# A change to a kernel

A Trainium2 kernel in raw Bass. Each change is traced through the code before it is run; then its result is given, and at the end why.

## The inputs

From the reference program:

~~~python
D_MODEL = 1024
BATCH = 1
SEQ = 1024
DEPTH = 2
GRID_W = 64
EPS = 1e-6
A_HEADS = 8
A_HEAD_DIM = D_MODEL // 16
A_WIDTH = A_HEADS * A_HEAD_DIM
CONV_WIDTH = 3
B_GROUPS = 4
B_GROUP_DIM = D_MODEL // 8
B_WIDTH = B_GROUPS * B_GROUP_DIM
EVEN_IN = 4 * A_WIDTH + 2 * B_WIDTH
EVEN_MIX = A_WIDTH + B_WIDTH
HEAD_DIM = 128
N_HEADS = D_MODEL // HEAD_DIM
N_KV_HEADS = N_HEADS // 4
Q_WIDTH = N_HEADS * HEAD_DIM
KV_WIDTH = N_KV_HEADS * HEAD_DIM
ODD_IN = 2 * Q_WIDTH + 2 * KV_WIDTH
ROPE_THETA = 10000.0
Q_BLOCK = 128
N_EVEN = (DEPTH + 1) // 2
N_ODD = DEPTH // 2
DEPTH_2 = 1
D_MIX = 2 * D_MODEL
D_POOL = D_MIX // 2
D_MLSTM = D_MIX - D_POOL
POOL_WINDOWS = (2, 4, 8, 16)
N_POOL_GROUPS = len(POOL_WINDOWS)
POOL_GROUP_DIM = D_POOL // N_POOL_GROUPS
N_HEADS_2 = 4
HEAD_DIM_2 = D_MLSTM // N_HEADS_2
QKV_BLOCK = 4
N_QKV_BLOCKS = D_MLSTM // QKV_BLOCK
CONV_WIDTH_2 = 5
CHUNK = 128
N_DIRS = 2
NEG_INF = -1e30
_drawn_inputs = setup_inputs
def setup_inputs(seed=0):
    out = dict(first_inputs(seed))
    for name, value in second_inputs(seed + 1).items():
        if name != "x":
            out[name + "_2"] = value
    return out
def setup_inputs(seed=0):
    import zlib
    import numpy as np
    out = dict(_drawn_inputs(seed))
    spreads = {}
    factors = {'norm_odd': 8.0, 'q_gain': 8.0, 'k_gain': 8.0, 'conv_b_2': 4.996}
    for name, (base, spread) in spreads.items():
        noise = np.random.default_rng([zlib.crc32(name.encode()), seed]).standard_normal(out[name].shape)
        drawn = base * np.exp(spread * noise) if base else spread * noise
        out[name] = __import__('jax').numpy.asarray(drawn.astype(out[name].dtype))
    for name, factor in factors.items():
        out[name] = (out[name] * factor).astype(out[name].dtype)
    return out
~~~

## The kernel

This version passes the check below. Parts that the changes do not touch are left out, as marked.

~~~python
from contextlib import ExitStack
import numpy as np
import concourse.bass as bass
from concourse import mybir
P = 128
S = 1024
D = 1024
KT = D // P
HALF = 512
EPS = 1e-6
F32 = mybir.dt.float32
F32R = mybir.dt.float32r
ALU = mybir.AluOpType
ACT = mybir.ActivationFunctionType
AX = mybir.AxisListType
AB = 4
RADIX = 8
HEADS, KV_HEADS = 8, 2
GROUP = HEADS // KV_HEADS
QT = S // P
SCORE_SCALE = float(P) ** -0.5
WINDOWS = (2, 4, 8, 16)
PAD = 8
MH = 4
MD = 256
VE = MD + 1
CH = S // P
NDIR = 2
TAPS2 = 5
NEG = -1e30
EVEN_IN, EVEN_OUT, ODD_IN, ODD_OUT, SEC_IN, SEC_OUT = 24, 8, 20, 8, 32, 16
BASE = np.cumsum([0, EVEN_IN, EVEN_OUT, ODD_IN, ODD_OUT, SEC_IN, SEC_OUT]).tolist()
UNITS = BASE[-1]
PARAMS = {}
# ... lines 35 to 40 left out
N_PARAMS = _at
def linker(eng, step):
    count = {}
    def link(instruction, semaphore=None):
        semaphore = step if semaphore is None else semaphore
        instruction.then_inc(semaphore, 1)
        count[id(semaphore)] = count.get(id(semaphore), 0) + 1
        eng.wait_ge(semaphore, count[id(semaphore)])
    def signal(semaphore):
        eng.sem_inc(semaphore, 1)
        count[id(semaphore)] = count.get(id(semaphore), 0) + 1
    return link, signal
def build(nc, x_t, weight_units, channel_params, ident_in, dft_d, dft_s, rope, edge, masks, block_mask,
          qkv_blocks, gate_w, gate_b, pool_w, reset_mask, out):
    ctx = ExitStack()
    with ctx:
        def sem(name):
            return ctx.enter_context(nc.semaphore(name))
        def dram(name, shape):
            return nc.dram_tensor(name, shape, F32).ap()
# ... lines 61 to 70 left out
        at = [-(-nc.sbuf_base // 32) * 32]
        def keep(name, shape, dt=F32):
            tensor = nc.alloc_sbuf_tensor_at(name, shape, dt, offset=at[0])
            size = 4
            for n in shape[1:]:
                size *= n
            at[0] += -(-size // 32) * 32
            assert at[0] <= nc.sbuf_usable_end, name
            return tensor
        par = keep("par", [P, N_PARAMS])
        ident = keep("ident", [P, P])
# ... lines 82 to 86 left out
        gain_both = keep("gain_both", [P, KT])
        w_raw = keep("w_raw", [P, 3, KT * P])
        w_hi = keep("w_hi", [P, 2, KT * P], F32R)
        w_lo = keep("w_lo", [P, 2, KT * P], F32R)
        def col(name, i=0):
            return par[:, PARAMS[name] + i:PARAMS[name] + i + 1]
        op_start = at[0]
        op_hi = keep("op_hi", [P, KT, S], F32R)
        op_lo = keep("op_lo", [P, KT, S], F32R)
        phase_start = at[0]
        xa = keep("xa", [P, KT, S])
        stage_a = keep("stage_a", [P, 2, S])
        sq_a = keep("sq_a", [P, 2, S])
        rstd_a = keep("rstd_a", [P, S])
        acc_a = keep("acc_a", [P, S])
        y_a = keep("y_a", [P, 2, S])
        tab_d = keep("tab_d", [P, 3, 2 * P])
        tab_s = keep("tab_s", [P, 2, RADIX, P])
        spec = keep("spec", [P, RADIX, 2 * P])
        parts = keep("parts", [P, RADIX, P])
        fold = keep("fold", [P, RADIX, P])
# ... lines 108 to 112 left out
        at[0] = phase_start + 4 * KT * S
        stage_y = keep("stage_y", [P, 6, S])
        at[0] = phase_start
# ... lines 116 to 124 left out
        rope_sb = keep("rope_sb", [P, 2, S])
        sz_q = keep("sz_q", [P, 2, S])
        q_raw = keep("q_raw", [P, 2, S])
        sq_b = keep("sq_b", [P, S])
        rstd_b = keep("rstd_b", [P, S])
        y_b = keep("y_b", [P, 2, S])
        stat_b = keep("stat_b", [P, 2, 4])
        at[0] = phase_start
        xc = keep("xc", [P, KT, S])
        stage_c = keep("stage_c", [P, 2, S])
        sq_c = keep("sq_c", [P, 2, S])
        rstd_c = keep("rstd_c", [P, S])
        rstd_g = keep("rstd_g", [P, S])
        acc_c = keep("acc_c", [P, S])
        acc_g = keep("acc_g", [P, S])
        last_g = keep("last_g", [P, S])
        at[0] = phase_start
        u_rows = keep("u_rows", [P, KT, S + 4])
        c_rows = keep("c_rows", [P, KT, S])
# ... lines 144 to 158 left out
        at[0] = op_start
# ... lines 160 to 165 left out
        at[0] = op_start + 4 * S * (2 * KT - 2)
        mz_sb = keep("mz_sb", [P, 2, S])
        assert at[0] <= phase_start
        h_tok = [nc.alloc_sbuf_tensor_at(f"h_tok{h}", [P, CH, MD], F32, offset=phase_start + 8 * h * S)
                 for h in range(MH)]
        at[0] = phase_start + 4 * KT * (2 * S + 4)
# ... lines 172 to 185 left out
        at[0] = y_d_start + 4 * 2 * S
# ... lines 187 to 194 left out
        at[0] = rows_start
        g_rows = keep("g_rows", [32, S])
        at[0] = rows_start
# ... lines 198 to 201 left out
        at[0] = op_start
# ... lines 203 to 209 left out
        pair = [ctx.enter_context(nc.psum_tensor(f"pair{i}", [P, S], F32)) for i in range(2)]
        aux = ctx.enter_context(nc.psum_tensor("aux", [P, 4 * HALF], F32))
# ... lines 212 to 214 left out
        w_loaded = [sem(f"w_loaded{i}") for i in range(3)]
        w_hi_done = sem("w_hi_done")
        w_split = sem("w_split")
        unit_done = sem("unit_done")
        pair_free = [sem(f"pair_free{i}") for i in range(2)]
        x_loaded = [sem(f"x_loaded{i}") for i in range(KT)]
        x_done = sem("x_done")
        sq_ready, stat_done, rstd_ready = sem("sq_ready"), sem("stat_done"), sem("rstd_ready")
        acc_ready, r_stored, r_loaded = sem("acc_ready"), sem("r_stored"), sem("r_loaded")
        hn_ready, hi_ready, op_ready = sem("hn_ready"), sem("hi_ready"), sem("op_ready")
        x_stored = sem("x_stored")
        y_in = [sem(f"y_in{i}") for i in range(KT)]
        y_made = sem("y_made")
        y_stored = [sem(f"y_stored{i}") for i in range(2)]
        dve_step, act_step = sem("dve_step"), sem("act_step")
        bu_ready, parts_ready, fft1_done = sem("bu_ready"), sem("parts_ready"), sem("fft1_done")
        spec_ready, fft2_done = sem("spec_ready"), sem("fft2_done")
        ax_ready, prod_done, szb_ready, sza_ready = sem("ax_ready"), sem("prod_done"), sem("szb_ready"), sem("sza_ready")
        qsq, qstat, qrstd, qr_ready = sem("qsq"), sem("qstat"), sem("qrstd"), sem("qr_ready")
# ... lines 234 to 259 left out
        bn_ready, rh_ready, ln_done, ht_done = sem("bn_ready"), sem("rh_ready"), sem("ln_done"), sem("ht_done")
        mz_in = [sem(f"mz_in{i}") for i in range(2)]
        out_made, out_stored = sem("out_made"), [sem(f"out_stored{i}") for i in range(2)]
        JOBS = BASE[5] + KT
        def job_of(unit):
            return unit if unit < BASE[5] else BASE[5] + (unit - BASE[5]) // 2
        def last_unit(job):
            return job if job < BASE[5] else BASE[5] + 2 * (job - BASE[5]) + 1
        def wait_job(eng, job):
            eng.wait_ge(unit_done, last_unit(job) + 1)
        OP0 = {"even": 0, "y1": KT, "odd": 2 * KT, "y2": 3 * KT, "in": 4 * KT, "y3": 5 * KT}
        UNIT0 = {"even": BASE[0], "y1": BASE[1], "odd": BASE[2], "y2": BASE[3], "in": BASE[4], "y3": BASE[5]}
        Y0 = {"y1": 0, "y2": KT, "y3": 2 * KT}
        Y_DRAM = {"y1": y1_dram, "y2": y2_dram, "y3": y3_dram}
        THROUGH = {"y1": KT - 2, "y2": KT - 1, "y3": 2 * KT - 2}
        STORED = {"y1": (0, 0), "y2": (3, 3), "y3": (7, 6)}
        def stored(layer, n):
            return 16 * (STORED[layer][n % 2] + n // 2 + 1)
        def back(layer, k):
            before = {"y1": 0, "y2": int(k < THROUGH["y1"]),
                      "y3": int(k % KT < THROUGH["y1"]) + int(k % KT < THROUGH["y2"])}[layer]
            return 16 * (before + k // KT + 1)
        def side_bank(h, n):
            if h >= 1:
                return pair[1][:, 0:HALF]
            return (pair[1][:, 0:HALF], pair[1][:, HALF:S], aux[:, 0:HALF], aux[:, HALF:S],
                    pair[0][:, 0:HALF], pair[0][:, HALF:S])[n]
        PREP_AT, SCORES_AT, WEIGHTS_AT, LN_AT, TURN_AT = 0, 8, 9, 2, (11, 13)
        ROWS_AT = 2
        block = ctx.enter_context(nc.Block())
        @block.sync
        def _(sp):
            loaded = [0]
            def weights_to(n):
                for u in range(loaded[0], min(n, UNITS)):
                    if u >= 3:
                        sp.wait_ge(w_split, u - 2)
                    sp.dma_start(w_raw[:, u % 3, :], weight_units[u]).then_inc(w_loaded[u % 3], 16)
                loaded[0] = max(loaded[0], n)
            def store_y(layer, n, buf):
                if n < THROUGH[layer]:
                    sp.wait_ge(y_made, Y0[layer] + n + 1)
                    sp.dma_start(Y_DRAM[layer][n], buf[:, n % 2, :]).then_inc(y_stored[n % 2], 16)
            def load_y(layer, k, buf, slots):
                sp.wait_ge(y_stored[k % 2], stored(layer, k))
                if k >= slots:
                    sp.wait_ge(op_ready, OP0[layer] + k - slots + 1)
                sp.dma_start(buf[:, k % slots, :], Y_DRAM[layer][k]).then_inc(y_in[k % KT], 16)
            for k in range(KT):
                sp.dma_start(xa[:, k, :], x_t[k]).then_inc(x_loaded[k], 16)
                if k == KT // 2:
                    weights_to(1)
            sp.dma_start(par[:, :], channel_params).then_inc(consts, 16)
            weights_to(2)
            sp.dma_start(ident[:, :], ident_in).then_inc(consts, 16)
            sp.dma_start(tab_d[:, :, :], dft_d).then_inc(tables_in, 16)
            sp.dma_start(tab_s[:, :, :, :], dft_s).then_inc(tables_in, 16)
            for j in range(AB):
# ... lines 318 to 320 left out
                if j == 2:
                    sp.wait_ge(op_ready, KT)
                    for k in range(THROUGH["y1"]):
                        load_y("y1", k, stage_y, 6)
            weights_to(BASE[2] + 3)
            for k in range(KT):
                sp.wait_ge(x_done, k + 1)
                sp.dma_start(x1_dram[k], xa[:, k, :]).then_inc(x_stored, 16)
            sp.wait_ge(op_ready, OP0["odd"] + KT)
            sp.wait_ge(x_stored, 16 * KT)
            sp.dma_start(rope_sb[:, :, :], rope).then_inc(rope_in, 16)
            for h in range(HEADS):
                weights_to(min(BASE[2] + 11 + 2 * h, BASE[3] + 3))
                store_y("y2", h, y_b)
                if h == HEADS - 2:
# ... lines 336 to 339 left out
                    for k in range(KT):
                        sp.dma_start(xc[:, k, :], x1_dram[k]).then_inc(x_loaded[k], 16)
            weights_to(BASE[3] + 4)
            sp.wait_ge(op_ready, OP0["y2"] + KT)
            sp.dma_start(blocks_d[:, :, :, :], qkv_blocks[1]).then_inc(consts_d, 16)
            sp.dma_start(bmask_d[:, :], block_mask).then_inc(consts_d, 16)
# ... lines 346 to 348 left out
            for k in range(KT):
                weights_to(BASE[3] + 5 + k)
                sp.wait_ge(x_done, KT + k + 1)
                sp.dma_start(x2_dram[k], xc[:, k, :]).then_inc(x_stored, 16)
            sp.wait_ge(rstd_ready, 4)
            sp.dma_start(r_dram, rstd_c[:, :]).then_inc(r_stored, 16)
# ... lines 355 to 365 left out
            def load_bm(h):
                if h >= 1:
                    sp.wait_ge(wt_made, NDIR * h)
                for d in range(NDIR):
                    sp.dma_start(bm_b[:, d, :], bm_dram[MH * d + h:MH * d + h + 1, :]
                                 .broadcast_to([P, S])).then_inc(bm_loaded, 16)
# ... lines 372 to 408 left out
            def load_mz(h):
                for t in range(2):
                    if h >= 1:
                        sp.wait_ge(y_made, Y0["y3"] + KT + 2 * h + t - 1)
                    sp.dma_start(mz_sb[:, t, :], mz_dram[2 * h + t]).then_inc(mz_in[t], 16)
# ... lines 414 to 429 left out
            for k in range(4, 6):
                load_y("y3", k, xf, KT)
            sp.wait_ge(ht_done, 2 * MH)
            for k in range(6, KT):
                load_y("y3", k, xf, KT)
            for k in range(KT, THROUGH["y3"]):
                load_y("y3", k, xf, KT)
            for k in range(KT):
                sp.wait_ge(op_ready, OP0["y3"] + max(q for q in range(THROUGH["y3"]) if q % KT == k) + 1)
                sp.dma_start(xf[:, k, :], x2_dram[k]).then_inc(x_loaded[k], 16)
            sp.wait_ge(op_ready, OP0["y3"] + 2 * KT)
            sp.wait_ge(r_stored, 16)
            sp.dma_start(rstd_f[:, :], r_dram).then_inc(r_loaded, 16)
# ... lines 443 to 449 left out
        def _(pool):
            def split(u):
                pool.wait_ge(w_loaded[u % 3], 16 * (u // 3 + 1))
                if u >= 2:
                    pool.wait_ge(unit_done, u - 1)
                    pool.wait_ge(w_split, u - 1)
                pool.tensor_copy(w_hi[:, u % 2, :], w_raw[:, u % 3, :]).then_inc(w_hi_done, 1)
                pool.wait_ge(w_hi_done, u + 1)
                pool.tensor_tensor(w_lo[:, u % 2, :], w_raw[:, u % 3, :], w_hi[:, u % 2, :],
                                   ALU.subtract).then_inc(w_split, 1)
            def mask(h):
                pool.wait_ge(bm_loaded, 32 * (h + 1))
                for d in range(NDIR):
                    rows = bm_b[:, d, :].rearrange("p (c s) -> p c s", c=CH)
                    pool.tensor_tensor(rows, rows, mask_sb[:, d, :].unsqueeze(1).broadcast_to([P, CH, P]),
                                       ALU.add).then_inc(bm_ready, 1)
            for u in range(BASE[5]):
                split(u)
            pool.wait_ge(consts_e, 48)
            mask(0)
            for u in range(BASE[5], BASE[5] + 2):
                split(u)
            for h in range(1, MH):
                mask(h)
            for u in range(BASE[5] + 2, UNITS):
                split(u)
        @block.tensor
        def _(pe):
            def unit(u, job, hi, lo, layer, kt0=0, wait_operand=False, first=True, last=True):
                pe.wait_ge(w_split, u + 1)
                if first and job >= 2:
                    pe.wait_ge(pair_free[job % 2], job // 2)
                acc = pair[job % 2]
                for k in range(KT):
                    if wait_operand:
                        pe.wait_ge(op_ready, OP0[layer] + kt0 + k + 1)
                    wh = w_hi[:, u % 2, k * P:(k + 1) * P]
                    wl = w_lo[:, u % 2, k * P:(k + 1) * P]
# ... lines 488 to 494 left out
            def norm_stats(n, acc, last, o, last_ready=None):
# ... lines 496 to 503 left out
                for half in range(2):
                    cols = slice(half * HALF, (half + 1) * HALF)
                    mm = pe.matmul(o[:, cols], ones[:, :], last[:, cols], start=False, stop=True)
                mm.then_inc(stat_done, 1)
            pe.wait_ge(ready0, 3)
            norm_stats(0, acc_a, sq_a[:, (KT - 1) % 2, :], aux[:, 0:S])
# ... lines 510 to 527 left out
            def fft_time(j):
                pe.wait_ge(spec_ready, j + 1)
                for k1 in range(RADIX):
                    o = aux[:, k1 * P:(k1 + 1) * P]
                    pe.matmul(o, spec[:, k1, 0:P], tab_s[:, 0, k1, :], start=True, stop=False)
                    mm = pe.matmul(o, spec[:, k1, P:2 * P], tab_s[:, 1, k1, :], start=False, stop=True)
                mm.then_inc(fft2_done, 1)
            for j in range(AB):
                for i in range(6):
                    u = 6 * j + i
                    unit(u, u, op_hi, op_lo, "even", wait_operand=(u == 0))
                    if i == 1:
                        fft_channels(j)
                    if i == 2:
                        fft_time(j)
            for e in range(KT):
                unit(BASE[1] + e, BASE[1] + e, op_hi, op_lo, "y1", wait_operand=(e == 0))
            norm_stats(1, acc_a, sq_a[:, (KT - 1) % 2, :], aux[:, 0:S])
            def v_transpose(g):
                pe.wait_ge(vt_ready, g + 1)
                if g >= 1:
                    pe.wait_ge(v_ready, g)
                for t in range(QT):
                    mm = pe.transpose(aux[:, 2 * HALF + t * P:2 * HALF + (t + 1) * P],
                                      prob[:, g, t * P:(t + 1) * P], ident[:, :])
                mm.then_inc(vtr_done, 1)
            for g in range(KV_HEADS):
                unit(BASE[2] + 2 * g, BASE[2] + 2 * g, op_hi, op_lo, "odd", wait_operand=(g == 0))
                unit(BASE[2] + 2 * g + 1, BASE[2] + 2 * g + 1, op_hi, op_lo, "odd")
                pe.wait_ge(qsq, g + 1)
# ... lines 558 to 582 left out
            def q_stats(h, c):
                pe.wait_ge(qsq, KV_HEADS + 2 * h + c + 1)
                if h >= 1:
                    pe.wait_ge(bg_free, 6 * h + 2 + c)
                else:
                    pe.wait_ge(qrstd, KV_HEADS)
                pe.matmul(side_bank(h, 2 + c), ones[:, :], sq_b[:, c * HALF:(c + 1) * HALF],
                          start=True, stop=True).then_inc(qstat, 1)
# ... lines 591 to 607 left out
            def turn(t):
                pe.wait_ge(p_ready, t + 1)
                if t >= 1:
                    pe.wait_ge(pt_ready, t)
                else:
                    pe.wait_ge(bg_free, 6)
                for k in range(QT):
                    mm = pe.transpose(pair[0][:, k * P:(k + 1) * P],
                                      prob[:, t % 2, k * P:(k + 1) * P], ident[:, :])
                mm.then_inc(t_done, 1)
            def weigh_values(m):
                pe.wait_ge(pt_ready, 2 * m + 2)
                if m >= 1:
                    pe.wait_ge(yq_done, m)
                g = m // 4 // GROUP
                for k in range(QT):
                    for n, (v, p) in enumerate(((v_hi, pt_hi), (v_hi, pt_lo), (v_lo, pt_hi))):
                        mm = pe.matmul(pair[1][:, HALF:HALF + 2 * P], v[:, g, k, :], p[:, k, :],
                                       start=(k == 0 and n == 0), stop=(k == QT - 1 and n == 2))
                mm.then_inc(pv_done, 1)
# ... lines 628 to 640 left out
            BESIDE = {0: [(0, 0, 0)], 1: [(0, 0, 1)], 2: [(0, 1, 0)], 3: [(0, 1, 1)],
# ... lines 642 to 658 left out
            for e in range(KT):
                unit(BASE[3] + e, BASE[3] + e, op_hi, op_lo, "y2", wait_operand=(e == 0))
                if e == 1:
                    pe.wait_ge(bdt_ready, 3 * KT)
# ... lines 663 to 684 left out
            for t in range(KT):
                unit(BASE[4] + t, BASE[4] + t, op_hi, op_lo, "in", wait_operand=(t == 0))
                if t >= 2:
                    gates(t - 2)
# ... lines 689 to 743 left out
            def head_scores(h):
                pe.wait_ge(prep_act, 8 * h + 8)
                for c in range(CH):
                    for i in range(2):
                        mm = pe.matmul(aux[:, c * P:(c + 1) * P], kw_t[:, h % 2, i, c * P:(c + 1) * P],
                                       q_t[:, h % 2, i, c * P:(c + 1) * P], start=(i == 0), stop=(i == 1))
                mm.then_inc(st_done, 1)
            def turn_head(h, i, o):
                pe.wait_ge(ln_done, h + 1)
                for c in range(CH):
                    mm = pe.transpose(o[:, c * P:(c + 1) * P], h_tok[h][:, c, i * P:(i + 1) * P],
                                      ident[:, :])
                mm.then_inc(ht_done, 1)
            for n in range(8):
                prepare(0, n)
            head_scores(0)
            for h in range(MH):
                for m in range(NDIR * CH):
# ... lines 762 to 790 left out
                        head_scores(h + 1)
                    if h >= 1 and m in TURN_AT:
                        if m == TURN_AT[0]:
                            pe.wait_ge(wt_made, NDIR * min(h + 2, MH))
                        else:
                            pe.wait_ge(ht_read, 2 * h - 1)
                        turn_head(h - 1, TURN_AT.index(m), aux[:, 0:S])
            pe.wait_ge(ht_read, 2 * (MH - 1))
            pe.wait_ge(state_ready, NDIR * (CH - 1) * MH)
            for i in range(2):
                turn_head(MH - 1, i, aux[:, i * S:(i + 1) * S])
            pe.wait_ge(acp_ready, NDIR * CH * MH)
            pe.wait_ge(h_done, NDIR * CH * MH)
            for e in range(KT):
                for i in range(2):
                    unit(BASE[5] + 2 * e + i, BASE[5] + e, o_hi, o_lo, "y3", kt0=KT * i,
                         wait_operand=(e == 0), first=(i == 0), last=(i == 1))
            norm_stats(3, acc_f, sq_f[:, (KT - 1) % 2, :], aux[:, 0:S])
        @block.scalar
        def _(act):
            link, signal = linker(act, act_step)
            def norm_squares(n, x, sq, acc, x0=None):
                for k in range(KT):
                    if x0 is None:
                        act.wait_ge(x_loaded[k], 16)
                    else:
                        act.wait_ge(x_done, x0 + k + 1)
                    if k >= 3:
                        act.wait_ge(acc_ready, (KT - 2) * n + k - 2)
                    link(act.activation(acc[:, :] if k == 0 else sq[:, k % 2, :], x[:, k, :], ACT.Square),
                         sq_ready)
            def norm_rstd(count, sums, rstd, bias=eps_col):
                link(act.activation(ln_ahead[:, :], bias[:, :], ACT.Ln, bias=bias[:, :]))
                act.wait_ge(stat_done, count)
                link(act.activation(rstd[:, :], sums, ACT.Ln, bias=bias[:, :], scale=1.0 / D))
                link(act.activation(rstd[:, :], rstd[:, :], ACT.Exp, scale=-0.5), rstd_ready)
            def split_norm(hn0, stage, hi):
                for k in range(KT):
                    act.wait_ge(hn_ready, hn0 + k + 1)
                    link(act.activation(hi[:, k, :], stage[:, k % 2, :], ACT.Copy), hi_ready)
            def y_hi(layer, k, src, hi):
                act.wait_ge(unit_done, UNIT0[layer])
                if k < THROUGH[layer]:
                    act.wait_ge(y_in[k % KT], back(layer, k))
                else:
                    act.wait_ge(y_made, Y0[layer] + k + 1)
                link(act.activation(hi[:, k, :], src, ACT.Copy), hi_ready)
            act.wait_ge(ready0, 3)
            norm_squares(0, xa, sq_a, acc_a)
            norm_rstd(1, aux[:, 0:S], rstd_a)
            split_norm(0, stage_a, op_hi)
            for j in range(AB):
                u = 6 * j
                wait_job(act, u)
                if j >= 1:
                    act.wait_ge(parts_ready, j)
                link(act.activation(bu[:, :, :].rearrange("p a b -> p (a b)"), pair[u % 2][:, :],
                                     ACT.Copy), bu_ready)
                signal(pair_free[u % 2])
                wait_job(act, u + 1)
                if j >= 1:
# ... lines 852 to 866 left out
                    act.wait_ge(y_stored[1], stored("y1", 2 * j - 1))
                link(act.activation(y_a[:, 1, :], pair[(u + 5) % 2][:, :], ACT.Silu), sza_ready)
                signal(pair_free[(u + 5) % 2])
            for k in range(KT):
                y_hi("y1", k, stage_y[:, k, :] if k < THROUGH["y1"] else y_a[:, k % 2, :], op_hi)
            act.wait_ge(op_ready, OP0["y1"] + KT)
            norm_squares(1, xa, sq_a, acc_a, 0)
            norm_rstd(2, aux[:, 0:S], rstd_a)
            act.wait_ge(unit_done, BASE[2])
            split_norm(KT, stage_a, op_hi)
            act.wait_ge(op_ready, OP0["odd"] + KT)
            act.wait_ge(x_stored, 16 * KT)
            def raw(n, src, cols, freed):
                if n >= 1:
                    act.wait_ge(q_ready, n)
                half = P // 2
                link(act.activation(q_raw[:, 0, cols], src, ACT.Copy))
                signal(freed)
                link(act.activation(sq_b[:, cols], q_raw[:, 0, cols], ACT.Square), qsq)
                link(act.activation(q_raw[0:half, 1, cols], q_raw[half:P, 0, cols], ACT.Copy))
                link(act.activation(q_raw[half:P, 1, cols], q_raw[0:half, 0, cols], ACT.Copy))
                signal(raw_ready)
            def head_rstd():
                link(act.activation(rstd_b[:, :], rstd_b[:, :], ACT.Exp, scale=-0.5), qrstd)
            def head_ln(src, cols):
                link(act.activation(rstd_b[:, cols], src, ACT.Ln, bias=eps_col[:, :], scale=1.0 / P))
            def split_hi(r, dst, cols):
                act.wait_ge(qr_ready, r + 1)
                link(act.activation(dst, q_raw[:, 0, cols], ACT.Copy), qhi_ready)
# ... lines 896 to 911 left out
            def columns(c):
                return slice(c * HALF, (c + 1) * HALF)
            def q_raw_half(h, c):
                u = BASE[2] + 4 + 2 * h
                if c == 0:
                    act.wait_ge(bg_done, 2 * h + 1)
                else:
                    act.wait_ge(unit_done, u + 1)
                raw(KV_HEADS + h, side_bank(h, c), columns(c), bg_free)
                if c == 1:
                    signal(pair_free[u % 2])
            def q_sums(h, c):
                act.wait_ge(qstat, KV_HEADS + 2 * h + c + 1)
                link(act.activation(rstd_b[:, columns(c)], side_bank(h, 2 + c), ACT.Copy))
                signal(bg_free)
                if c == 1:
                    head_ln(rstd_b[:, :], whole)
                    head_rstd()
            def q_hi_head(h):
                if h >= 2:
                    act.wait_ge(s_done, QT * (h - 1))
                split_hi(KV_HEADS + h, q_hi[:, h % 2, :], whole)
            def z_half(h, c):
                u = BASE[2] + 5 + 2 * h
                if c == 0:
                    act.wait_ge(bg_done, 2 * h + 2)
                    if h >= 2:
                        act.wait_ge(yq_done, 4 * (h - 1))
                else:
                    act.wait_ge(unit_done, u + 1)
                link(act.activation(sz_q[:, h % 2, columns(c)], side_bank(h, 4 + c), ACT.Copy))
                signal(bg_free)
                if c == 1:
                    signal(pair_free[u % 2])
            def gate_silu(h):
                link(act.activation(sz_q[:, h % 2, :], sz_q[:, h % 2, :], ACT.Silu), szq_ready)
            def exponentials(t):
                act.wait_ge(neg_ready, t + 1)
                if t >= 2:
                    act.wait_ge(t_done, t - 1)
                link(act.activation(prob[:, t % 2, :], aux[:, (t % 2) * S:(t % 2 + 1) * S], ACT.Exp,
                                     bias=stat_b[:, t % 2, 0:1], scale=SCORE_SCALE,
                                     accum_out=stat_b[:, t % 2, 1:2]), exp_done)
            def turned(t):
                act.wait_ge(t_done, t + 1)
                if t >= 2:
                    act.wait_ge(pv_done, t // 2)
                link(act.activation(pt_hi[:, :, (t % 2) * P:(t % 2 + 1) * P],
                                     pair[0][:, :].rearrange("p (k q) -> p k q", k=QT),
                                     ACT.Copy), pt_hi_ready)
# ... lines 962 to 969 left out
            for t in range(QT * HEADS):
# ... lines 971 to 984 left out
                    q_raw_half(h + 1, i // 2)
                if beside and i in (5, 7):
                    z_half(h + 1, i // 2 - 2)
                if not beside and i >= 1:
                    y_hi("y2", i - 1, q_raw[:, (i - 1) % 2, :], op_hi)
            y_hi("y2", KT - 1, y_b[:, (KT - 1) % 2, :], op_hi)
            norm_squares(2, xc, sq_c, acc_c, KT)
            norm_rstd(3, aux[:, S:2 * S], rstd_g, eps2_col)
            act.wait_ge(unit_done, BASE[4])
            split_norm(2 * KT, stage_c, op_hi)
            norm_rstd(4, aux[:, 0:S], rstd_c)
            act.wait_ge(r_stored, 16)
            act.wait_ge(op_ready, OP0["in"] + KT)
            act.wait_ge(x_stored, 32 * KT)
            act.wait_ge(pads_ready, 1)
            def conv_silu(t):
                act.wait_ge(conv_done, t + 1)
                link(act.activation(c_rows[:, t, :], conv_acc[:, t % 2, 0:S], ACT.Silu), c_ready)
            for t in range(KT):
# ... lines 1004 to 1032 left out
            def reversed_row(row):
                return row[:, ::-1]
            def log_sigmoid():
                act.wait_ge(rows_in, 16 * 5)
                act.wait_ge(rows_clear, 3)
                link(act.activation(t_row[:, :], f_row[:, :], ACT.Abs))
                link(act.activation(t_row[:, :], t_row[:, :], ACT.Exp, scale=-1.0))
                link(act.activation(t_row[:, :], t_row[:, :], ACT.Ln, bias=ones[0:36, 0:1]), row_act)
# ... lines 1041 to 1084 left out
            def decayed(h, q):
                d, c = q // CH, q % CH
                if q == 0:
                    act.wait_ge(gt_ready, 1)
                if c == 0:
                    act.wait_ge(bm_ready, NDIR * h + d + 1)
                r = MH * d + h
                cols = slice(c * P, (c + 1) * P)
                link(act.activation(bm_b[:, d, cols], bm_b[:, d, cols], ACT.Exp,
                                     bias=g_tok[:, c, r:r + 1]), e_ready)
            def head_factor(h):
                act.wait_ge(bn_ready, h + 1)
                if h >= 1:
                    act.wait_ge(ln_done, h)
                link(act.activation(rstd_h[:, :], bn2[:, :, 1], ACT.Ln, bias=eps_col[:, :]))
                link(act.activation(rstd_h[:, :], rstd_h[:, :], ACT.Exp, scale=-0.5), rh_ready)
# ... lines 1101 to 1124 left out
            for k in range(2 * KT):
                y_hi("y3", k, xf[:, k % KT, :] if k < THROUGH["y3"] else out_e[:, k % 2, :], o_hi)
            norm_squares(3, xf, sq_f, acc_f, 2 * KT)
            norm_rstd(5, aux[:, 0:S], rstd_f)
        @block.vector
        def _(dve):
            link, signal = linker(dve, dve_step)
            def low_part(lo, full, hi, done):
                link(dve.tensor_tensor(lo, full, hi, ALU.subtract), done)
            def norm_apply(n, x, stage, rstd, gain, hn0, op0):
                dve.wait_ge(rstd_ready, n + 1)
                for k in range(KT + 1):
                    if k < KT:
                        link(dve.scalar_tensor_tensor(out=stage[:, k % 2, :], in0=x[:, k, :], scalar=gain(k),
                                               in1=rstd[:, :], op0=ALU.mult, op1=ALU.mult), hn_ready)
                    if k >= 1:
                        low(k - 1, stage[:, (k - 1) % 2, :], op0)
            def low(k, full, op0, hi=None, lo=None):
                dve.wait_ge(hi_ready, op0 + k + 1)
                low_part((op_lo if lo is None else lo)[:, k, :], full,
                         (op_hi if hi is None else hi)[:, k, :], op_ready)
            def accumulate(n, k, sq, acc, weighted=None):
                dve.wait_ge(sq_ready, KT * n + k + 1)
                if weighted is not None:
                    if k == 0:
                        link(dve.tensor_scalar(weighted[:, :], acc[:, :], gain2[:, 0:1], None, ALU.mult))
                    else:
                        link(dve.scalar_tensor_tensor(out=weighted[:, :], in0=sq[:, k % 2, :],
                                                      scalar=gain2[:, k:k + 1], in1=weighted[:, :],
                                                      op0=ALU.mult, op1=ALU.add))
                if k >= 1:
                    link(dve.tensor_tensor(acc[:, :], acc[:, :], sq[:, k % 2, :], ALU.add), acc_ready)
            def free(unit_no):
                signal(pair_free[job_of(unit_no) % 2])
# ... lines 1159 to 1162 left out
            link(dve.memset(u_pad[:, S + 1:S + 2], 0.0))
            for k in range(KT - 1):
                accumulate(0, k, sq_a, acc_a)
            dve.wait_ge(consts, 32)
            final = par[:, PARAMS["final_norm"]:PARAMS["final_norm"] + KT]
            link(dve.tensor_tensor(gain2[:, :], final, final, ALU.mult))
            link(dve.tensor_scalar(gain2[:, :], gain2[:, :], EPS, None, ALU.add))
            link(dve.tensor_tensor(gain_both[:, :], final,
                                   par[:, PARAMS["norm_in"]:PARAMS["norm_in"] + KT], ALU.mult))
            norm_apply(0, xa, stage_a, rstd_a, lambda k: col("norm_even", k), 0, 0)
            R2 = float(np.sqrt(0.5))
            for j in range(AB):
                dve.wait_ge(bu_ready, j + 1)
                link(dve.tensor_tensor(fold[:, 0:4, :], bu[:, 0:4, :], bu[:, 4:8, :], ALU.add))
                link(dve.tensor_tensor(fold[:, 4:8, :], bu[:, 0:4, :], bu[:, 4:8, :], ALU.subtract))
                if j >= 1:
                    dve.wait_ge(fft1_done, j)
                link(dve.tensor_tensor(bu[:, 0:2, :], fold[:, 0:2, :], fold[:, 2:4, :], ALU.add))
                link(dve.tensor_tensor(parts[:, 4:6, :], fold[:, 0:2, :], fold[:, 2:4, :], ALU.subtract))
                link(dve.tensor_tensor(bu[:, 2, :], fold[:, 5, :], fold[:, 7, :], ALU.subtract))
                link(dve.tensor_tensor(bu[:, 3, :], fold[:, 5, :], fold[:, 7, :], ALU.add))
                link(dve.tensor_tensor(parts[:, 0, :], bu[:, 0, :], bu[:, 1, :], ALU.add))
                link(dve.tensor_tensor(parts[:, 1, :], bu[:, 0, :], bu[:, 1, :], ALU.subtract))
                def combine(dst, a, scale, b, op, done=None):
                    link(dve.scalar_tensor_tensor(out=dst, in0=a, scalar=scale, in1=b, op0=ALU.mult, op1=op), done)
# ... lines 1188 to 1218 left out
            def add_residual(unit0, k, x):
                job = unit0 + k
                wait_job(dve, job)
                link(dve.tensor_tensor(x[:, k, :], pair[job % 2][:, :], x[:, k, :], ALU.add), x_done)
                signal(pair_free[job % 2])
            for k in range(KT):
                if k >= 1:
                    accumulate(1, k - 1, sq_a, acc_a)
                add_residual(BASE[1], k, xa)
            norm_apply(1, xa, stage_a, rstd_a, lambda k: col("norm_odd", k), KT, OP0["odd"])
            dve.wait_ge(x_stored, 16 * KT)
            dve.wait_ge(op_ready, OP0["odd"] + KT)
            dve.wait_ge(rope_in, 16)
            def rotate(r, gain, cols):
                dve.wait_ge(raw_ready, r + 1)
                for n in range(2):
                    link(dve.scalar_tensor_tensor(out=q_raw[:, n, cols], in0=q_raw[:, n, cols],
                                                  scalar=col(gain, n), in1=rope_sb[:, n, cols],
                                                  op0=ALU.mult, op1=ALU.mult))
                link(dve.tensor_tensor(q_raw[:, 0, cols], q_raw[:, 0, cols], q_raw[:, 1, cols], ALU.add))
            def scale_head(n):
                dve.wait_ge(qrstd, n + 1)
                link(dve.tensor_tensor(q_raw[:, 0, :], q_raw[:, 0, :], rstd_b[:, :], ALU.mult), qr_ready)
            def split_lo(r, lo, hi, cols):
                dve.wait_ge(qhi_ready, r + 1)
                low_part(lo, q_raw[:, 0, cols], hi, q_ready)
# ... lines 1245 to 1252 left out
            def q_rotate_half(h, c):
                rotate(KV_HEADS + 2 * h + c, "q_gain", slice(c * HALF, (c + 1) * HALF))
            def q_lo_head(h):
                split_lo(KV_HEADS + h, q_lo[:, h % 2, :], q_hi[:, h % 2, :], whole)
            def maxima(t):
                dve.wait_ge(s_done, t + 1)
                if t >= 2:
                    dve.wait_ge(exp_done, t - 1)
                link(dve.reduce_max(stat_b[:, t % 2, 2:3], aux[:, (t % 2) * S:(t % 2 + 1) * S], AX.X))
                link(dve.tensor_scalar(stat_b[:, t % 2, 0:1], stat_b[:, t % 2, 2:3], -SCORE_SCALE, None,
                                ALU.mult), neg_ready)
            def normalise(t):
                dve.wait_ge(exp_done, t + 1)
                link(dve.reciprocal(stat_b[:, t % 2, 3:4], stat_b[:, t % 2, 1:2]))
                link(dve.tensor_scalar(prob[:, t % 2, :], prob[:, t % 2, :], stat_b[:, t % 2, 3:4], None,
                                ALU.mult), p_ready)
            def turned_low(t):
                dve.wait_ge(pt_hi_ready, t + 1)
                cols = slice((t % 2) * P, (t % 2 + 1) * P)
                low_part(pt_lo[:, :, cols], pair[0][:, :].rearrange("p (k q) -> p k q", k=QT),
                         pt_hi[:, :, cols], pt_ready)
            def gate_values(n):
                h, m = n // 4, n % 4
                dve.wait_ge(pv_done, n + 1)
                if m == 0:
                    dve.wait_ge(szq_ready, h + 1)
                    if h >= 2:
                        dve.wait_ge(y_stored[h % 2], stored("y2", h - 2))
                cols = slice(m * 2 * P, (m + 1) * 2 * P)
                link(dve.tensor_tensor(y_b[:, h % 2, cols], pair[1][:, HALF:HALF + 2 * P],
                                sz_q[:, h % 2, cols], ALU.mult), yq_done)
                if m == 3:
                    signal(y_made)
# ... lines 1286 to 1313 left out
            def block_diagonal(dst, blocks, mask, done=None):
                link(dve.tensor_tensor(dst.rearrange("p (m o) -> p m o", o=4),
                                       blocks.unsqueeze(1).broadcast_to([P, 32, 4]),
                                       mask[:, :].unsqueeze(2).broadcast_to([P, 32, 4]), ALU.mult), done)
            for i in range(3 * KT):
                block_diagonal(bdt[:, i, :], blocks_d[:, i % 3, i // 3, :], bmask_d, bdt_ready)
            for k in range(KT):
                dve.wait_ge(x_loaded[k], 32)
                if k >= 1:
                    accumulate(2, k - 1, sq_c, acc_c, acc_g)
                add_residual(BASE[3], k, xc)
                if k == 2:
                    dve.wait_ge(weff_done, 1)
                    link(dve.tensor_copy(gw_eff[:, :, :].rearrange("p a b -> p (a b)"),
                                         aux[:, 0:2 * KT * 16]), weff_ready)
            dve.wait_ge(sq_ready, 3 * KT)
            link(dve.tensor_scalar(last_g[:, :], sq_c[:, (KT - 1) % 2, :], gain2[:, KT - 1:KT], None,
                                   ALU.mult), last_g_made)
            norm_apply(2, xc, stage_c, rstd_g, lambda k: gain_both[:, k:k + 1], 2 * KT, OP0["in"])
            dve.wait_ge(op_ready, OP0["in"] + KT)
            dve.wait_ge(x_stored, 32 * KT)
            for t in range(KT):
                link(dve.memset(u_rows[:, t, 0:2], 0.0))
                link(dve.memset(u_rows[:, t, 2 + S:4 + S], 0.0))
            link(dve.memset(pool_pad[:, 0:PAD], 0.0))
            link(dve.memset(pool_pad[:, PAD + S:2 * PAD + S], 0.0), pads_ready)
            for t in range(KT):
                dve.wait_ge(u_ready, t + 1)
# ... lines 1342 to 1409 left out
            def by_chunk(row):
                return row[:, :].rearrange("p (c s) -> p c s", c=CH)
# ... lines 1412 to 1430 left out
            def weigh_scores(h, d):
                dve.wait_ge(st_done, h + 1)
                dve.wait_ge(e_ready, NDIR * CH * h + CH * (d + 1))
                link(dve.tensor_tensor(kw_t[:, h % 2, d, :], aux[:, 0:S], bm_b[:, d, :], ALU.mult), wt_made)
            def weigh_keys(h, m):
                n, d = m // 2, m % 2
                ks = NDIR * (CH - 1) * h + m
                c = n if d == 0 else CH - 1 - n
                if m == 0:
                    dve.wait_ge(prep_act, 8 * h + 8)
                if ks >= 2:
                    dve.wait_ge(upd_done, ks - 1)
                r = 16 + MH * d + h
                link(dve.tensor_scalar(k_w[:, d, :], k_tok[:, h % 2, c, :], g_tok[:, c, r:r + 1], None,
                                ALU.mult), kw_ready)
# ... lines 1446 to 1479 left out
            def norm_sums():
                for c in range(CH):
                    link(dve.bn_aggr(bn2[:, c, :], bn6[:, c, :]))
                signal(bn_ready)
            def norm_step(h, c):
                if c == 0:
                    dve.wait_ge(rh_ready, h + 1)
                link(dve.tensor_scalar(h_tok[h][:, c, :], h_tok[h][:, c, :], bn2[:, c, 0:1],
                                      rstd_h[:, c:c + 1], ALU.subtract, ALU.mult))
                if c == CH - 1:
                    signal(ln_done)
            def out_skip(h, i):
                n = 2 * h + i
                if h >= 1:
                    dve.wait_ge(y_stored[i], stored("y3", KT + 2 * h - 2 + i))
                link(dve.tensor_scalar(out_e[:, i, :], c_rows[:, n, :], col("skip", n), None, ALU.mult))
            def out_gain(h, i, src):
                n = 2 * h + i
                dve.wait_ge(ht_done, n + 1)
                link(dve.scalar_tensor_tensor(out=out_e[:, i, :], in0=src, scalar=col("mh_norm", n),
                                            in1=out_e[:, i, :], op0=ALU.mult, op1=ALU.add), ht_read)
            def out_gate(h, i):
                dve.wait_ge(mz_in[i], 16 * (h + 1))
                link(dve.tensor_tensor(out_e[:, i, :], out_e[:, i, :], mz_sb[:, i, :], ALU.mult), y_made)
# ... lines 1504 to 1529 left out
            def y_low(k):
                low(k, xf[:, k % KT, :] if k < THROUGH["y3"] else out_e[:, k % 2, :], OP0["y3"], o_hi, o_lo)
# ... lines 1532 to 1592 left out
def _units(w, blocks):
    out = []
    for b in blocks:
        cols, k0 = b if isinstance(b, tuple) else (b, 0)
        part = w[k0 * P:(k0 + KT) * P][:, cols]
        out.append(part.reshape(KT, P, P).transpose(1, 0, 2).reshape(P, KT * P))
    return out
def kernel(**inputs):
# ... lines 1601 to 1603 left out
    def cols(b):
        return np.arange(b * P, (b + 1) * P)
# ... lines 1606 to 1623 left out
    def by_block(v):
        return v.reshape(-1, P).T
    def taps(v):
        return v.reshape(v.shape[0], -1, P).transpose(2, 1, 0).reshape(P, -1)
    params = {"norm_even": by_block(a["norm_even"][0]), "conv_w": taps(a["conv_w"][0]),
              "norm_odd": by_block(a["norm_odd"][0]), "final_norm": by_block(a["final_norm"]),
              "norm_in": by_block(a["norm_in_g_2"][0]), "norm_out": by_block(a["norm_out_g_2"]),
              "q_gain": np.stack([a["q_gain"][0][pair_order], a["q_gain"][0][np.roll(pair_order, P // 2)]], 1),
              "k_gain": np.stack([a["k_gain"][0][pair_order], a["k_gain"][0][np.roll(pair_order, P // 2)]], 1),
              "pool_scale": by_block(a["pool_scale_2"][0]), "conv_w2": taps(a["conv_w_2"][0]),
# ... lines 1634 to 1647 left out
    args = {k: nc.dram_tensor(k, v.shape, mybir.dt.from_np(v.dtype), kind="ExternalInput").ap()
            for k, v in arrays.items()}
    out = nc.dram_tensor("out", [KT, P, S], F32, kind="ExternalOutput").ap()
# ... lines 1651 to 1654 left out
~~~

## The check

Each version is built for the chip and then run in the instruction-level simulator with its race detector on. The run must end, and the outputs must be finite and agree with the reference within bounds. A version can fail by a data race, a semaphore race, a deadlock, NaN or inf, wrong values, a read of memory that it has not written, or a refusal by the build. The simulator fills memory that was never written with NaN and refuses most reads of bytes that still belong to an earlier tile. The race detector takes semaphore waits and drains, with what follows from them, as order. Queue order serves between TensorE's matmuls and transposes, except in the row-tile case below; on another engine it does not order a compute instruction's write after an earlier compute instruction's read, whatever the distance. It also counts as data races, when nothing orders them, two engines on one PSUM bank and 32-partition quadrant, reads included; two matmuls from different row tiles of one tiling mode into one bank and quadrant; and two Pool instructions in which different Q7 cores both read or both write the same 16 partitions, the cores being counted from each operand's start partition. A wait on an engine's compute instruction covers its earlier compute instructions. Most reads of SBUF or PSUM bytes last written under another tensor's name are refused, padding included.

## Change 1, to the kernel above

~~~diff
--- before.py
+++ after.py
@@ -95,7 +95,8 @@
         op_lo = keep("op_lo", [P, KT, S], F32R)
         phase_start = at[0]
         xa = keep("xa", [P, KT, S])
-        stage_a = keep("stage_a", [P, 2, S])
+        stage_n = nc.alloc_sbuf_tensor_at("stage_n", [P, 4, S], F32, offset=at[0])
+        at[0] += 2 * 4 * S
         sq_a = keep("sq_a", [P, 2, S])
         rstd_a = keep("rstd_a", [P, S])
         acc_a = keep("acc_a", [P, S])
@@ -131,7 +132,7 @@
         stat_b = keep("stat_b", [P, 2, 4])
         at[0] = phase_start
         xc = keep("xc", [P, KT, S])
-        stage_c = keep("stage_c", [P, 2, S])
+        at[0] += 2 * 4 * S
         sq_c = keep("sq_c", [P, 2, S])
         rstd_c = keep("rstd_c", [P, S])
         rstd_g = keep("rstd_g", [P, S])
@@ -221,6 +222,7 @@
         x_done = sem("x_done")
         sq_ready, stat_done, rstd_ready = sem("sq_ready"), sem("stat_done"), sem("rstd_ready")
         acc_ready, r_stored, r_loaded = sem("acc_ready"), sem("r_stored"), sem("r_loaded")
+        low_made = sem("low_made")
         hn_ready, hi_ready, op_ready = sem("hn_ready"), sem("hi_ready"), sem("op_ready")
         x_stored = sem("x_stored")
         y_in = [sem(f"y_in{i}") for i in range(KT)]
@@ -463,8 +465,16 @@
                     rows = bm_b[:, d, :].rearrange("p (c s) -> p c s", c=CH)
                     pool.tensor_tensor(rows, rows, mask_sb[:, d, :].unsqueeze(1).broadcast_to([P, CH, P]),
                                        ALU.add).then_inc(bm_ready, 1)
+            def norm_low(n, op0):
+                for k in range(1, KT, 2):
+                    pool.wait_ge(hi_ready, op0 + k + 1)
+                    pool.tensor_tensor(op_lo[:, k, :], stage_n[:, k % 4, :], op_hi[:, k, :],
+                                       ALU.subtract).then_inc(low_made, 1)
+            NORM_BEFORE = {BASE[0]: (0, OP0["even"]), BASE[2]: (1, OP0["odd"]), BASE[4]: (2, OP0["in"])}
             for u in range(BASE[5]):
                 split(u)
+                if u - 1 in NORM_BEFORE:
+                    norm_low(*NORM_BEFORE[u - 1])
             pool.wait_ge(consts_e, 48)
             mask(0)
             for u in range(BASE[5], BASE[5] + 2):
@@ -797,8 +807,12 @@
                         turn_head(h - 1, TURN_AT.index(m), aux[:, 0:S])
             pe.wait_ge(ht_read, 2 * (MH - 1))
             pe.wait_ge(state_ready, NDIR * (CH - 1) * MH)
-            for i in range(2):
-                turn_head(MH - 1, i, aux[:, i * S:(i + 1) * S])
+            for c in range(CH):
+                pe.wait_ge(ln_done, MH + c)
+                for i in range(2):
+                    mm = pe.transpose(aux[:, i * S + c * P:i * S + (c + 1) * P],
+                                      h_tok[MH - 1][:, c, i * P:(i + 1) * P], ident[:, :])
+            mm.then_inc(ht_done, 2)
             pe.wait_ge(acp_ready, NDIR * CH * MH)
             pe.wait_ge(h_done, NDIR * CH * MH)
             for e in range(KT):
@@ -824,10 +838,10 @@
                 act.wait_ge(stat_done, count)
                 link(act.activation(rstd[:, :], sums, ACT.Ln, bias=bias[:, :], scale=1.0 / D))
                 link(act.activation(rstd[:, :], rstd[:, :], ACT.Exp, scale=-0.5), rstd_ready)
-            def split_norm(hn0, stage, hi):
+            def split_norm(hn0, hi):
                 for k in range(KT):
                     act.wait_ge(hn_ready, hn0 + k + 1)
-                    link(act.activation(hi[:, k, :], stage[:, k % 2, :], ACT.Copy), hi_ready)
+                    link(act.activation(hi[:, k, :], stage_n[:, k % 4, :], ACT.Copy), hi_ready)
             def y_hi(layer, k, src, hi):
                 act.wait_ge(unit_done, UNIT0[layer])
                 if k < THROUGH[layer]:
@@ -838,7 +852,7 @@
             act.wait_ge(ready0, 3)
             norm_squares(0, xa, sq_a, acc_a)
             norm_rstd(1, aux[:, 0:S], rstd_a)
-            split_norm(0, stage_a, op_hi)
+            split_norm(0, op_hi)
             for j in range(AB):
                 u = 6 * j
                 wait_job(act, u)
@@ -873,7 +887,7 @@
             norm_squares(1, xa, sq_a, acc_a, 0)
             norm_rstd(2, aux[:, 0:S], rstd_a)
             act.wait_ge(unit_done, BASE[2])
-            split_norm(KT, stage_a, op_hi)
+            split_norm(KT, op_hi)
             act.wait_ge(op_ready, OP0["odd"] + KT)
             act.wait_ge(x_stored, 16 * KT)
             def raw(n, src, cols, freed):
@@ -991,7 +1005,7 @@
             norm_squares(2, xc, sq_c, acc_c, KT)
             norm_rstd(3, aux[:, S:2 * S], rstd_g, eps2_col)
             act.wait_ge(unit_done, BASE[4])
-            split_norm(2 * KT, stage_c, op_hi)
+            split_norm(2 * KT, op_hi)
             norm_rstd(4, aux[:, 0:S], rstd_c)
             act.wait_ge(r_stored, 16)
             act.wait_ge(op_ready, OP0["in"] + KT)
@@ -1131,14 +1145,20 @@
             link, signal = linker(dve, dve_step)
             def low_part(lo, full, hi, done):
                 link(dve.tensor_tensor(lo, full, hi, ALU.subtract), done)
-            def norm_apply(n, x, stage, rstd, gain, hn0, op0):
+            def norm_apply(n, x, rstd, gain, hn0, op0):
                 dve.wait_ge(rstd_ready, n + 1)
-                for k in range(KT + 1):
+                for k in range(KT + 2):
                     if k < KT:
-                        link(dve.scalar_tensor_tensor(out=stage[:, k % 2, :], in0=x[:, k, :], scalar=gain(k),
-                                               in1=rstd[:, :], op0=ALU.mult, op1=ALU.mult), hn_ready)
-                    if k >= 1:
-                        low(k - 1, stage[:, (k - 1) % 2, :], op0)
+                        if k == 2:
+                            dve.wait_ge(stat_done, (1, 2, 4)[n])
+                        link(dve.scalar_tensor_tensor(out=stage_n[:, k % 4, :], in0=x[:, k, :],
+                                               scalar=gain(k), in1=rstd[:, :], op0=ALU.mult,
+                                               op1=ALU.mult), hn_ready)
+                    if k % 2 and k < KT:
+                        low(k - 1, stage_n[:, (k - 1) % 4, :], op0)
+                    if k % 2 and k >= 3:
+                        dve.wait_ge(low_made, KT // 2 * n + (k - 1) // 2)
+                        signal(op_ready)
             def low(k, full, op0, hi=None, lo=None):
                 dve.wait_ge(hi_ready, op0 + k + 1)
                 low_part((op_lo if lo is None else lo)[:, k, :], full,
@@ -1169,7 +1189,7 @@
             link(dve.tensor_scalar(gain2[:, :], gain2[:, :], EPS, None, ALU.add))
             link(dve.tensor_tensor(gain_both[:, :], final,
                                    par[:, PARAMS["norm_in"]:PARAMS["norm_in"] + KT], ALU.mult))
-            norm_apply(0, xa, stage_a, rstd_a, lambda k: col("norm_even", k), 0, 0)
+            norm_apply(0, xa, rstd_a, lambda k: col("norm_even", k), 0, 0)
             R2 = float(np.sqrt(0.5))
             for j in range(AB):
                 dve.wait_ge(bu_ready, j + 1)
@@ -1225,7 +1245,7 @@
                 if k >= 1:
                     accumulate(1, k - 1, sq_a, acc_a)
                 add_residual(BASE[1], k, xa)
-            norm_apply(1, xa, stage_a, rstd_a, lambda k: col("norm_odd", k), KT, OP0["odd"])
+            norm_apply(1, xa, rstd_a, lambda k: col("norm_odd", k), KT, OP0["odd"])
             dve.wait_ge(x_stored, 16 * KT)
             dve.wait_ge(op_ready, OP0["odd"] + KT)
             dve.wait_ge(rope_in, 16)
@@ -1329,7 +1349,7 @@
             dve.wait_ge(sq_ready, 3 * KT)
             link(dve.tensor_scalar(last_g[:, :], sq_c[:, (KT - 1) % 2, :], gain2[:, KT - 1:KT], None,
                                    ALU.mult), last_g_made)
-            norm_apply(2, xc, stage_c, rstd_g, lambda k: gain_both[:, k:k + 1], 2 * KT, OP0["in"])
+            norm_apply(2, xc, rstd_g, lambda k: gain_both[:, k:k + 1], 2 * KT, OP0["in"])
             dve.wait_ge(op_ready, OP0["in"] + KT)
             dve.wait_ge(x_stored, 32 * KT)
             for t in range(KT):
@@ -1486,7 +1506,7 @@
                     dve.wait_ge(rh_ready, h + 1)
                 link(dve.tensor_scalar(h_tok[h][:, c, :], h_tok[h][:, c, :], bn2[:, c, 0:1],
                                       rstd_h[:, c:c + 1], ALU.subtract, ALU.mult))
-                if c == CH - 1:
+                if c == CH - 1 or h == MH - 1:
                     signal(ln_done)
             def out_skip(h, i):
                 n = 2 * h + i
~~~

### Trace

1. Hunks in order, no judgement yet.
 - `stage_a` becomes `stage_n` [P,4,S], while `at[0]` moves only `2 * 4 * S` = 8192 bytes.
 - `stage_c` is replaced by the same 8192-byte step.
 - A semaphore `low_made` is new.
 - Pool gains `norm_low` (odd k of `op_lo`), called after `split` of units 1, 33 and 61.
 - The last head's PE turn goes chunk by chunk on `ln_done`, with one `ht_done` increment of 2.
 - `split_norm` reads `stage_n[:, k % 4]`; its three calls follow.
 - DVE `norm_apply` uses four slots and runs to KT+2. It makes only even lows and signals `op_ready` for the odd ones; its calls follow.
 - `norm_step` signals `ln_done` per chunk for head 3.

2. Space and aliasing. `stage_n` starts at phase_start + 32768 and spans 16384 bytes. `sq_a` starts 8192 bytes after it, so slots 2 and 3 are exactly `sq_a` slots 0 and 1. In phase C, `xc` is also 32768 bytes, so `sq_c` falls on the same bytes. Total growth is zero. Does a read under the wrong name follow? Each slot of `stage_n` is written by DVE before ACT, DVE or Pool reads it, and `sq_a` is rewritten by ACT (k=1 slot 1, k=2 slot 0) before norm 1 reads it. No such read appears.

3. Can DVE write slot 2 or 3 while a square is still needed? Slot 2 (sq slot 0) is last read by DVE's own accumulate of k=6, which is linked. Slot 3 (sq slot 1) holds k=7 and is read by PE in `norm_stats`. DVE waits `stat_done` (1, 2, 4) before k=2. For norms 0 and 1 `rstd_ready` already implies this. For norm 2, value 4 is the second statistic on `acc_c`. Its place on PE is left out (663 to 684); the old ACT code needed it for `norm_rstd(4)` before freeing any "in" pair, so it precedes unit t=2 at the latest. The exact place is unseen and no verdict rests on it.

4. Reuse of the four slots. hn4 overwrites slot 0: `low(0)` ran on DVE at k=1 after `hi_ready` op0+1, so ACT's read is over too. hn5 overwrites slot 1: DVE waited `low_made` 4n+1 at k=3, so Pool's read ended, and Pool had waited `hi_ready` op0+2. hn6 follows `low(2)`, which is linked; hn7 follows `low_made` 4n+2 at k=5. All four reuses are ordered.

5. Pool placement. `norm_low(0, 0)` follows `split(1)`, which waits only for weights. `norm_low(1, ..)` follows `split(33)`, which needs `unit_done` 32, already owed by the y1 units. Unit 32 needs `w_split` 33, given before `norm_low`. For unit 60, `split(61)` needs `unit_done` 60. SP's unit 63 load needs `w_split` 61, given by `split(60)`. No cycle closes here. `low_made` reaches 4, 8, 12, matching `KT // 2 * n + (k - 1) // 2` at k=9: 4n+4. Operands are SBUF, which Pool may read and write.

6. What does each value of `op_ready` now mean? Hand run for norm 0, base 0.
 - k=1: `low(0)` increments `op_ready` to 1.
 - k=3: `low(2)` increments it to 2; then DVE waits `low_made` 1 and signals 3.
 - k=5: `low(4)` gives 4; `low_made` 2; signal 5.
 - k=7: `low(6)` gives 6; `low_made` 3; signal 7.
 - k=9: `low_made` 4; signal 8.
 The total of 8 is right, so every wait for the full KT is still correct.

7. Does PE wait only for the total? No: `unit(u, u, op_hi, op_lo, "even", wait_operand=(u == 0))` runs `pe.wait_ge(op_ready, OP0[layer] + kt0 + k + 1)` for each k. For k=0 it needs 1: block 0 is done. For k=1 it needs 2, and by step 6 value 2 comes from `low(2)`. At that point blocks 0 and 2 of `op_lo` are made, but block 1 is Pool's. DVE has not yet waited on `low_made` 1.

8. Is Pool's write of `op_lo[:, 1, :]` ordered before PE's use some other way? `low(2)` waits `hi_ready` 3, which is ACT progress, not Pool's. PE's `w_split` wait for unit 0 is value 1, met by `split(0)`, which precedes `norm_low` on Pool. `low_made` is waited on only by DVE, after the increment to 2. PE itself does not wait on it. So neither chain covers Pool's instruction, and the Trainium skill's overview treats the engines as independent processors that only semaphores order. The matmul lines 488 to 494 are left out; the printed loop sets the wait for block k directly before that block's weights, and `lo` is a parameter of the unit, so block 1 of `op_lo` is read under this wait.

9. Middle and late trips. PE k=2 needs 3: blocks 0, 2, 1 are made, which is sound. PE k=3 needs 4, met by `low(4)`, with block 3 pending on Pool. PE k=5 needs 6, met by `low(6)`, with block 5 pending. PE k=7 needs 8, sound. The same pattern returns at "odd" (unit 32) and "in" (unit 60), where `wait_operand` holds for the first unit.

10. Could the outcome be NaN rather than a race? At k=1, Pool starts after `hi_ready` 2, while DVE still makes hn2, hn3 and `low(2)`, three full-width passes, before value 2. The Trainium skill puts a two-input Pool op at roughly twice DVE's time, so in the simulator Pool probably finishes first and the values may well be right. The missing order remains for the detector.

11. The last head. `ln_done` is 3 after heads 0 to 2, then 4 to 11, and `MH + c` is 4 to 11, matching. `turn_head` for h up to 2 and `head_factor` need at most 3. One increment of 2 takes `ht_done` from 6 to 8, satisfying `out_gain` for n=6 and 7. PE writes `aux` after the same `ht_read` and `state_ready` waits. This hunk holds.

12. Weighing. The space, slot reuse and Pool order hold. The renumbered `op_ready` is the fault: on every schedule Pool's write of `op_lo[:, 1, :]` and PE's read of it in unit 0 have nothing between them. It is met first, in the first unit, so the forecast is a data race report.

Verdict before the run: it fails with a data race (chance of passing: 5 in 100).

### Result

The version failed with a data race.

~~~text
RaceCondition: Single-core race (core 0)
READ(op_lo_61) without proper synchronization with prior op WRITE(op_lo_61) which is Pool instruction #10, but this READ is only synchronized with Pool instructions through #7.
Prior Instruction I-689 :  PL TensorTensor wait:S[hi_ready]>=2 out=[dt.float32r@op_lo_61_set+1024:[[8192, 128], [1, 1024]]] in=[dt.float32@stage_n_63_set+1024:[[4096, 128], [1, 1024]], dt.float32r@op_hi_60_set+1024:[[8192, 128], [1, 1024]]] op=AluOpType.subtract  update:S[low_made]++1
Current Instruction I-1381 :  PE Matmult out=[dt.float32@pair0_set:[[1024, 128], [1, 512]]] in=[dt.float32r@op_lo_61_set+1024:[[8192, 128], [1, 512]], dt.float32r@w_hi_58_set+128:[[2048, 128], [1, 128]]] start_tensor_calc=False stop_tensor_calc=False tile_size=(128, 128) tile_position=(0, 0) 
~~~

## Trying a fix

Step 7 found it: `op_lo_61_set+1024` is block 1, written by Pool #10 behind `hi_ready` 2. PE's I-1381 read is synchronized only through Pool #7. A repair must signal each odd block before the next even `low`, in all three norms.

~~~diff
--- before.py
+++ after.py
@@ -1155,9 +1155,9 @@
                                                scalar=gain(k), in1=rstd[:, :], op0=ALU.mult,
                                                op1=ALU.mult), hn_ready)
-                    if k % 2 and k < KT:
-                        low(k - 1, stage_n[:, (k - 1) % 4, :], op0)
                     if k % 2 and k >= 3:
                         dve.wait_ge(low_made, KT // 2 * n + (k - 1) // 2)
                         signal(op_ready)
+                    if k % 2 and k < KT:
+                        low(k - 1, stage_n[:, (k - 1) % 4, :], op0)
             def low(k, full, op0, hi=None, lo=None):
                 dve.wait_ge(hi_ready, op0 + k + 1)
~~~

Counts 1 to 8 now follow blocks 0 to 7, so each PE wait covers its block, Pool's included. The total and the slot reuse are unchanged. The earlier `low_made` wait needs only an `hi_ready` value that ACT gives from `hn_ready`, so no cycle arises. The remaining risk is a fault the first one hid: the left-out place of the fourth `stat_done`, or the last head's earlier writes to `aux`. Both likely hold, so a pass is favoured. Chance of passing: 85 in 100.

The patched version passed the check.

The pass confirms that the reported race is gone and that the counts, the wait for `stat_done` 4 and the last head's turn hold in the simulator; the patched version was not run on a chip. The patch cures the fault in all three norms through the shared `norm_apply`. DVE's `low(2)`, `low(4)` and `low(6)` now wait for Pool's preceding odd block. The split of the work stays. The try says that a repair must signal each odd block before the next even `low`; that is too strict. PE could instead wait on `low_made` itself before it reads each odd block. That repair was not run.

## Why change 1 failed

A counter that a consumer reads as a block index must, at each value v that the consumer waits for, cover block v-1, unless the consumer is ordered after that block in some other way. When the blocks are counted in their own order, value v covers blocks 0 to v-1. The rule comes from the code's use of `op_ready` and from the Trainium skill's overview, by which engines are ordered only through semaphores. Before the change DVE made every low part in block order, and each increment came from the instruction that made its block. A chip could be harmed as well: if Pool is late, PE reads stale bytes of `op_lo`. Wrong values on a chip were not run.

The trace in hindsight. Steps 6 to 8 decided it, and they hold. The message settles the doubt of step 8 over the matmul lines left out. Step 3 left PE's place for statistic 4 to unseen lines, and step 10 guessed at timing. Step 3 was wrong that no verdict rests on that place, and its bound of unit t=2 was too loose. PE's first "in" unit waits for block 1, which DVE signals only after its wait for `stat_done` 4, so a statistic placed after that unit would deadlock. The passing run of the patched version shows that step 3's wait ends in the simulator, and so that PE issues the statistic before that wait for block 1; the exact line stays unseen. It also bears out the slot reuse of step 4, the splits of step 5 and the `ln_done` counts of step 11. No second fault showed.

To carry over. When a change splits the making of numbered blocks between two engines but keeps one counter that a consumer reads block by block, list which blocks are made at each intermediate count, since a correct total does not show that the order is right.
